# Row sums over the last axis, scaled by a constant multiplier

A Trainium2 kernel in Tile, and a series of changes to it. Each change is traced through the code, then its result is given.

The input is 16384 rows of 1024 floats. One head row per partition, seven blocks of 15 or 16 rows per partition and a last block of 16 rows per partition are loaded by DMAs that SP issues, the blocks through three rotating buffers. VectorE sums the blocks and multiplies by `mul`; ScalarE sums the head row, half of the seventh block and six rows of the last block with a scaled Copy that accumulates. The last row is cut in three, two parts of which land in `end`, and `final` adds the partial sums kept there. Each load has its own semaphore, `dve_done` and `act_done` count engine results, and SP issues each store after waits on those counts or on `summed_up`.

## The reference

~~~python
import numpy as np
def setup_inputs():
    batch, seq, dim = 32, 512, 1024
    return {
        "x": np.random.randn(batch, seq, dim).astype(np.float32),
        "multiplier": 0.5,
    }
def reference(x: np.ndarray, multiplier: float) -> np.ndarray:
    return (np.sum(x, axis=-1) * multiplier).astype(np.float32)
import numpy as _np_drawn
_drawn = setup_inputs
def setup_inputs():
    _np_drawn.random.seed(59236596)
    return _drawn()
~~~

## The kernel

This version passes the check below.

~~~python
from contextlib import ExitStack
import concourse.bass as bass
import concourse.tile as tile
from concourse import mybir
from concourse._compat import with_exitstack
@with_exitstack
def kernel_body(
    ctx: ExitStack,
    tc: tile.TileContext,
    x: bass.AP,
    multiplier: float,
    out: bass.AP,
):
    nc = tc.nc
    tc.close()
    tc.compile()
    nc.switch_body("work")
    P = nc.NUM_PARTITIONS
    fp32 = mybir.dt.float32
    ADD = mybir.AluOpType.add
    x_flat = x.flatten_outer_dims()
    N, D = x_flat.shape
    rows = N // P
    out_flat = out.rearrange("b s -> (b s)")
    mul = float(multiplier)
    B = 16
    n_blocks = rows // B
    assert N == P * rows and rows == n_blocks * B
    Q = 32
    sizes = [B - 1] + [B] * (n_blocks - 2)
    own = 1 + sum(sizes)
    x_rows = x_flat[P : P * own, :].rearrange("(p c) d -> p c d", p=P)
    x_last = x_flat[P * own : N, :].rearrange("(p c) d -> p c d", p=P)
    out_head = out_flat[0:P].rearrange("(q c) -> q c", c=Q)
    out_rows = out_flat[P : P * own].rearrange("(p c) -> p c", p=P)
    out_last = out_flat[P * own : N].rearrange("(p c) -> p c", p=P)
    def sbuf(name, *shape):
        return ctx.enter_context(nc.sbuf_tensor(name, list(shape), fp32)).ap()
    bufs = 3
    buf = [sbuf(f"xb{i}", P, B, D) for i in range(bufs)]
    sums = sbuf("sums", P, rows)
    res = sbuf("res", P, rows)
    head = sbuf("head", P, 1, D)
    column = sbuf("column", P, Q)
    row = sbuf("row", P, Q)
    cuts = [384, 736, D]
    at = 368
    end = sbuf("end", P, at + D - cuts[1])
    def sem(name):
        return nc.alloc_semaphore(name=name)
    dve_done = sem("dve_done")
    act_done = sem("act_done")
    counts = {"dve": 0, "act": 0}
    def marks(i, engine):
        s = dve_done if engine == "dve" else act_done
        i.then_inc(s, 1)
        counts[engine] += 1
        return counts[engine]
    def load(name, dst, src, free=None, behind=None):
        landed = sem(name)
        i = nc.sync.dma_start(out=dst, in_=src)
        if free is not None:
            i.wait_op(dve_done, free, "sem-ge")
        if behind is not None:
            i.wait_op(behind, 16, "sem-ge")
        i.then_inc(landed, 16)
        return landed
    def act_row(t, r, dst):
        return nc.scalar.activation(
            out=t[:, r, :],
            in_=t[:, r, :],
            func=mybir.ActivationFunctionType.Copy,
            scale=mul,
            accum_out=dst,
        )
    def dve_sum(row, dst, scale):
        mid = row.shape[-1] // 2
        return nc.vector.tensor_tensor_reduce(
            out=row[:, 0:mid],
            in0=row[:, 0:mid],
            in1=row[:, mid:],
            scale=scale,
            scalar=0.0,
            op0=ADD,
            op1=ADD,
            accum_out=dst,
        )
    landed_head = load("landed_head", head[:, 0, :], x_flat[0:P, :])
    cleared = marks(nc.vector.memset(column, 0.0), "dve")
    nc.scalar.wait_ge(landed_head, 16)
    nc.scalar.wait_ge(dve_done, cleared)
    summed = marks(act_row(head, 0, column[:, 0:1]), "act")
    turned = nc.vector.transpose(out=row, in_=column)
    turned.wait_op(act_done, summed, "sem-ge")
    marks(turned, "dve")
    freed = []
    blocks = []
    for b, n in enumerate(sizes):
        c0 = 1 + sum(sizes[:b])
        t = buf[b % bufs][:, 0:n, :]
        landed = load(
            f"landed{b}",
            t,
            x_rows[:, c0 - 1 : c0 - 1 + n, :],
            freed[b - bufs] if b >= bufs else None,
        )
        blocks.append(landed)
        h = n if b < n_blocks - 2 else n // 2
        nc.vector.wait_ge(landed, 16)
        done = marks(
            nc.vector.reduce_sum(
                out=sums[:, c0 : c0 + h], in_=t[:, 0:h, :], axis=mybir.AxisListType.X
            ),
            "dve",
        )
        freed.append(done)
        scaled = nc.vector.tensor_single_scalar(
            out=res[:, c0 : c0 + h],
            in_=sums[:, c0 : c0 + h],
            scalar=mul,
            op=mybir.AluOpType.mult,
        )
        scaled.wait_op(dve_done, done, "sem-ge")
        early_dve = marks(scaled, "dve")
        if h < n:
            nc.scalar.wait_ge(landed, 16)
            for r in range(h, n):
                i = act_row(t, r, res[:, c0 + r : c0 + r + 1])
            early_act = marks(i, "act")
    c0 = own
    t = buf[(n_blocks - 1) % bufs]
    nc.sync.wait_ge(dve_done, freed[n_blocks - 1 - bufs])
    flat = t.rearrange("p c d -> p (c d)")
    flat_last = x_last.rearrange("p c d -> p (c d)")
    bounds = [0, 10 * D, 14 * D, 15 * D + cuts[0]]
    landed = [
        load(f"landed_p{k}", flat[:, lo:hi], flat_last[:, lo:hi], free, behind)
        for k, (lo, hi, free, behind) in enumerate(
            zip(
                bounds[:-1],
                bounds[1:],
                (None, None, freed[n_blocks - 3]),
                (None, blocks[n_blocks - 3], None),
            )
        )
    ]
    landed_end = [
        load(f"landed_e{k}", end[:, to : to + hi - lo], x_last[:, B - 1, lo:hi], free, behind)
        for k, (to, lo, hi, free, behind) in enumerate(
            (
                (0, cuts[0], cuts[1], None, blocks[n_blocks - 2]),
                (at, cuts[1], D, freed[n_blocks - 2], None),
            )
        )
    ]
    nc.sync.wait_ge(dve_done, early_dve)
    early = nc.sync.dma_start(out=out_rows, in_=res[:, 1:own])
    early.wait_op(act_done, early_act, "sem-ge")
    early_stored = sem("early_stored")
    early.then_inc(early_stored, 16)
    first = nc.sync.dma_start(out=out_head, in_=row[0:P:Q, :])
    first_stored = sem("first_stored")
    first.then_inc(first_stored, 16)
    summed_up = sem("summed_up")
    on_act = {1, 4, 7, 9, 13, 14}
    for k, (lo, hi) in enumerate(((0, 10), (10, 14), (14, 15))):
        on = [r for r in range(lo, hi) if r in on_act]
        nc.scalar.wait_ge(landed[k], 16)
        for r in on:
            i = act_row(t, r, res[:, c0 + r : c0 + r + 1])
        if k == len(landed) - 1:
            i.then_inc(summed_up, 1)
        on = [r for r in range(lo, hi) if r not in on_act]
        nc.vector.wait_ge(landed[k], 16)
        for r in on:
            dve_sum(t[:, r, :], res[:, c0 + r : c0 + r + 1], mul)
    dve_sum(t[:, B - 1, 0 : cuts[0]], end[:, at - 2 : at - 1], 1.0)
    nc.vector.wait_ge(landed_end[0], 16)
    second = dve_sum(end[:, 0 : cuts[1] - cuts[0]], end[:, at - 1 : at], 1.0)
    second.then_inc(landed_end[1], 1)
    final = dve_sum(end[:, at - 2 :], res[:, rows - 1 : rows], mul)
    final.wait_op(landed_end[1], 17, "sem-ge")
    final.then_inc(summed_up, 1)
    store = nc.sync.dma_start(out=out_last, in_=res[:, own:])
    store.wait_op(summed_up, 2, "sem-ge")
    stored = sem("stored")
    store.then_inc(stored, 16)
    nc.sync.wait_ge(early_stored, 16)
    nc.sync.wait_ge(first_stored, 16)
    nc.sync.drain()
    nc.sync.wait_ge(stored, 16)
    def start_loads_at_entry(nc_):
        entry, *rest = nc_.main_func.blocks
        is_sp = lambda i: i.engine == mybir.EngineType.SP
        is_load = lambda i: type(i).__name__ == "InstDMACopy"
        for block in rest:
            body = list(block.instructions)
            own = [i for i in body if is_sp(i)]
            if not any(is_load(i) for i in own):
                continue
            lead = []
            for i in own:
                if not is_load(i) or i.sync_info.on_wait:
                    break
                lead.append(i)
            names = {i.name for i in lead}
            block.instructions = [i for i in body if i.name not in names]
            head = list(entry.instructions)
            at = next(
                k for k, i in enumerate(head) if is_sp(i) and type(i).__name__ == "InstDrain"
            )
            entry.instructions = head[:at] + lead + head[at:]
            return
    nc.at_finalize(start_loads_at_entry)
_INS = ['x', 'multiplier']
_OUTS = [((32, 512), 'float32')]
_NUMBERS = {'multiplier': 0.5}
def kernel(**inputs):
    import numpy as _np
    import concourse.bacc as _bacc
    import concourse.tile as _tile
    from concourse import mybir as _mybir
    from concourse.bass_utils import run_bass_kernel_spmd as _run
    nc = _bacc.Bacc("TRN2", target_bir_lowering=False, num_devices=1)
    arrays, args = {}, []
    for name in _INS:
        if name in _NUMBERS:
            args.append(_NUMBERS[name])
            continue
        a = _np.ascontiguousarray(inputs[name])
        if a.dtype.kind in "iu":
            a = a.astype(_np.int64)
        arrays[f"in_{name}_dram"] = a
        args.append(nc.dram_tensor(f"in_{name}_dram", a.shape, _mybir.dt.from_np(a.dtype), kind="ExternalInput").ap())
    for i, (shape, dtype) in enumerate(_OUTS):
        dt = _mybir.dt.from_np(_np.dtype(dtype))
        args.append(nc.dram_tensor(f"out_{i}_dram", shape, dt, kind="ExternalOutput").ap())
    with _tile.TileContext(nc) as tc:
        kernel_body(tc, *args)
    r = _run(nc, [arrays], core_ids=[0])
    got = tuple(r.results[0][f"out_{i}_dram"] for i in range(len(_OUTS)))
    return got[0]
~~~

## The check

Each version is built for the chip and then run in the instruction-level simulator with its race detector on. The run must end, and the outputs must be finite and agree with the reference within bounds. A version can fail by a data race (a PSUM bank conflict among them), a semaphore race, a deadlock, NaN or inf, wrong values, a read of memory that it has not written, or a refusal by the build. The simulator fills memory that was never written with NaN and refuses most reads of bytes that still belong to an earlier tile. Tile gives a tile its slot at its first write; tiles of one tag take their slots in the order in which the code first writes them, while other ready work may be reordered; a deadlock over slots is found when the kernel is built.

## Change 1, to the kernel above

~~~diff
--- before.py
+++ after.py
@@ -27,12 +27,14 @@
     n_blocks = rows // B
     assert N == P * rows and rows == n_blocks * B
     Q = 32
-    sizes = [B - 1] + [B] * (n_blocks - 2)
-    own = 1 + sum(sizes)
-    x_rows = x_flat[P : P * own, :].rearrange("(p c) d -> p c d", p=P)
+    H = 2
+    sizes = [B - H] + [B] * (n_blocks - 2)
+    own = H + sum(sizes)
+    x_head = x_flat[0 : P * H, :].rearrange("(p c) d -> p c d", p=P)
+    x_rows = x_flat[P * H : P * own, :].rearrange("(p c) d -> p c d", p=P)
     x_last = x_flat[P * own : N, :].rearrange("(p c) d -> p c d", p=P)
-    out_head = out_flat[0:P].rearrange("(q c) -> q c", c=Q)
-    out_rows = out_flat[P : P * own].rearrange("(p c) -> p c", p=P)
+    out_head = out_flat[0 : P * H].rearrange("(q c) -> q c", c=Q * H)
+    out_rows = out_flat[P * H : P * own].rearrange("(p c) -> p c", p=P)
     out_last = out_flat[P * own : N].rearrange("(p c) -> p c", p=P)
     def sbuf(name, *shape):
         return ctx.enter_context(nc.sbuf_tensor(name, list(shape), fp32)).ap()
@@ -40,9 +42,10 @@
     buf = [sbuf(f"xb{i}", P, B, D) for i in range(bufs)]
     sums = sbuf("sums", P, rows)
     res = sbuf("res", P, rows)
-    head = sbuf("head", P, 1, D)
-    column = sbuf("column", P, Q)
-    row = sbuf("row", P, Q)
+    head = sbuf("head", P, H, D)
+    columns = [sbuf(f"column{j}", P, Q) for j in range(H)]
+    turns = [sbuf(f"turn{j}", P, Q) for j in range(H)]
+    row = sbuf("row", P, Q, H)
     cuts = [384, 736, D]
     at = 368
     end = sbuf("end", P, at + D - cuts[1])
@@ -85,23 +88,29 @@
             op1=ADD,
             accum_out=dst,
         )
-    landed_head = load("landed_head", head[:, 0, :], x_flat[0:P, :])
-    cleared = marks(nc.vector.memset(column, 0.0), "dve")
+    landed_head = load("landed_head", head, x_head)
+    for column in columns:
+        cleared = marks(nc.vector.memset(column, 0.0), "dve")
     nc.scalar.wait_ge(landed_head, 16)
     nc.scalar.wait_ge(dve_done, cleared)
-    summed = marks(act_row(head, 0, column[:, 0:1]), "act")
-    turned = nc.vector.transpose(out=row, in_=column)
-    turned.wait_op(act_done, summed, "sem-ge")
-    marks(turned, "dve")
+    for j, column in enumerate(columns):
+        summed = marks(act_row(head, j, column[:, 0:1]), "act")
+    nc.vector.wait_ge(act_done, summed)
+    for column, turn in zip(columns, turns):
+        turned = marks(nc.vector.transpose(out=turn, in_=column), "dve")
+    for j, turn in enumerate(turns):
+        woven = nc.vector.tensor_copy(out=row[:, :, j], in_=turn)
+        woven.wait_op(dve_done, turned, "sem-ge")
+        marks(woven, "dve")
     freed = []
     blocks = []
     for b, n in enumerate(sizes):
-        c0 = 1 + sum(sizes[:b])
+        c0 = H + sum(sizes[:b])
         t = buf[b % bufs][:, 0:n, :]
         landed = load(
             f"landed{b}",
             t,
-            x_rows[:, c0 - 1 : c0 - 1 + n, :],
+            x_rows[:, c0 - H : c0 - H + n, :],
             freed[b - bufs] if b >= bufs else None,
         )
         blocks.append(landed)
@@ -154,7 +163,7 @@
         )
     ]
     nc.sync.wait_ge(dve_done, early_dve)
-    early = nc.sync.dma_start(out=out_rows, in_=res[:, 1:own])
+    early = nc.sync.dma_start(out=out_rows, in_=res[:, H:own])
     early.wait_op(act_done, early_act, "sem-ge")
     early_stored = sem("early_stored")
     early.then_inc(early_stored, 16)
~~~

The change gives the head block two rows per partition, sums each into its own column, transposes both columns and interleaves them in `row`. Two things are to be checked: whether the store's source `row[0:P:Q, :]`, now with three axes, matches `out_head` in shape and element order, and whether each `woven` copy runs after the transpose it reads and before the store that reads `row`.

`row` is `[P, Q, H]`, 128 × 32 × 2, so `row[0:P:Q, :]` takes partitions 0, 32, 64 and 96 with 64 adjacent values each. `out_head` is 4 × 64, also 256 elements. `x_head` puts rows 2p and 2p+1 on partition p, and ScalarE leaves their sums, scaled by `mul`, in column 0 of `columns[0]` and `columns[1]`. The VectorE transpose works on 32 × 32 blocks, so `turns[j]` on partition 32q holds at position k the sum of row 64q + 2k + j. `row[:, :, j]` places it at offset 2k + j, which is `out_head[q, 2k + j]`.

On `dve_done` the memsets make 1 and 2, the transposes 3 and 4, the copies 5 and 6. `turned` ends at 4 and both `woven` copies wait for 4, so both transposes are complete. The seven blocks add two each, so `early_dve` is 20, the total ever made. SP waits for 20 ahead of `first`; that needs every increment, both copies included, so the store reads a finished `row`.

Verdict: it passes the check.

Result: the version passed the check.

## Change 2, to the kernel above

~~~diff
--- before.py
+++ after.py
@@ -56,14 +56,18 @@
         i.then_inc(s, 1)
         counts[engine] += 1
         return counts[engine]
-    def load(name, dst, src, free=None, behind=None):
+    def load(name, dst, src, free=None, behind=None, groups=(P,)):
         landed = sem(name)
-        i = nc.sync.dma_start(out=dst, in_=src)
-        if free is not None:
-            i.wait_op(dve_done, free, "sem-ge")
-        if behind is not None:
-            i.wait_op(behind, 16, "sem-ge")
-        i.then_inc(landed, 16)
+        p0 = 0
+        for n in groups:
+            i = nc.sync.dma_start(out=dst[p0 : p0 + n], in_=src[p0 : p0 + n])
+            if free is not None and p0 == 0:
+                i.wait_op(dve_done, free, "sem-ge")
+            if behind is not None and p0 == 0:
+                i.wait_op(behind, 16, "sem-ge")
+            i.then_inc(landed, 16)
+            p0 += n
+        assert p0 == P
         return landed
     def act_row(t, r, dst):
         return nc.scalar.activation(
@@ -133,23 +137,33 @@
     flat = t.rearrange("p c d -> p (c d)")
     flat_last = x_last.rearrange("p c d -> p (c d)")
     bounds = [0, 10 * D, 14 * D, 15 * D + cuts[0]]
+    groups = ((P,), (P,), (P,))
     landed = [
-        load(f"landed_p{k}", flat[:, lo:hi], flat_last[:, lo:hi], free, behind)
-        for k, (lo, hi, free, behind) in enumerate(
+        load(f"landed_p{k}", flat[:, lo:hi], flat_last[:, lo:hi], free, behind, parts)
+        for k, (lo, hi, free, behind, parts) in enumerate(
             zip(
                 bounds[:-1],
                 bounds[1:],
                 (None, None, freed[n_blocks - 3]),
                 (None, blocks[n_blocks - 3], None),
+                groups,
             )
         )
     ]
+    groups_end = (112, 8, 8)
     landed_end = [
-        load(f"landed_e{k}", end[:, to : to + hi - lo], x_last[:, B - 1, lo:hi], free, behind)
-        for k, (to, lo, hi, free, behind) in enumerate(
+        load(
+            f"landed_e{k}",
+            end[:, to : to + hi - lo],
+            x_last[:, B - 1, lo:hi],
+            free,
+            behind,
+            parts,
+        )
+        for k, (to, lo, hi, free, behind, parts) in enumerate(
             (
-                (0, cuts[0], cuts[1], None, blocks[n_blocks - 2]),
-                (at, cuts[1], D, freed[n_blocks - 2], None),
+                (0, cuts[0], cuts[1], None, blocks[n_blocks - 2], groups_end),
+                (at, cuts[1], D, freed[n_blocks - 2], None, (P,)),
             )
         )
     ]
@@ -165,17 +179,17 @@
     on_act = {1, 4, 7, 9, 13, 14}
     for k, (lo, hi) in enumerate(((0, 10), (10, 14), (14, 15))):
         on = [r for r in range(lo, hi) if r in on_act]
-        nc.scalar.wait_ge(landed[k], 16)
+        nc.scalar.wait_ge(landed[k], 16 * len(groups[k]))
         for r in on:
             i = act_row(t, r, res[:, c0 + r : c0 + r + 1])
         if k == len(landed) - 1:
             i.then_inc(summed_up, 1)
         on = [r for r in range(lo, hi) if r not in on_act]
-        nc.vector.wait_ge(landed[k], 16)
+        nc.vector.wait_ge(landed[k], 16 * len(groups[k]))
         for r in on:
             dve_sum(t[:, r, :], res[:, c0 + r : c0 + r + 1], mul)
     dve_sum(t[:, B - 1, 0 : cuts[0]], end[:, at - 2 : at - 1], 1.0)
-    nc.vector.wait_ge(landed_end[0], 16)
+    nc.vector.wait_ge(landed_end[0], 16 * len(groups_end))
     second = dve_sum(end[:, 0 : cuts[1] - cuts[0]], end[:, at - 1 : at], 1.0)
     second.then_inc(landed_end[1], 1)
     final = dve_sum(end[:, at - 2 :], res[:, rows - 1 : rows], mul)
~~~

The change lets `load` split a transfer by partition groups on one semaphore, and splits the first `end` load into 112, 8 and 8 partitions. Two things are to be checked: whether the wait on `landed_end[0]` is met only once all three pieces have landed, and whether the pieces after the first, which carry no wait of their own, may safely write `end` when they issue.

`landed_e0` is incremented by the three transfers of `groups_end = (112, 8, 8)`, 16 each, and by no other instruction, so its total is 48. VectorE waits for `16 * len(groups_end)`, which is 48. Every increment of every piece is needed for that, so behind the wait partitions 0–111, 112–119 and 120–127 have all landed, the 128 that `second` reads. Each `landed[k]` has one group, and its waits ask for 16 × 1 against one load of 16.

The test `p0 == 0` leaves the wait on `blocks[n_blocks - 2]` to the first piece. The other two write `end[112:120, 0:352]` and `end[120:128, 0:352]`, because `cuts[1] - cuts[0]` is 352. No earlier instruction reads or writes those bytes: the `landed_e1` load fills columns 368 to 655, and the partial sums sit in columns 366 and 367. `second` touches columns 0 to 351 only behind the wait for 48. The three pieces cover disjoint partitions, so the unguarded writes overlap nothing.

Verdict: it passes the check.

Result: the version passed the check.

## Change 3, on top of change 2

~~~diff
--- before.py
+++ after.py
@@ -189,7 +189,7 @@
         for r in on:
             dve_sum(t[:, r, :], res[:, c0 + r : c0 + r + 1], mul)
     dve_sum(t[:, B - 1, 0 : cuts[0]], end[:, at - 2 : at - 1], 1.0)
-    nc.vector.wait_ge(landed_end[0], 16 * len(groups_end))
+    nc.vector.wait_ge(landed_end[0], 16)
     second = dve_sum(end[:, 0 : cuts[1] - cuts[0]], end[:, at - 1 : at], 1.0)
     second.then_inc(landed_end[1], 1)
     final = dve_sum(end[:, at - 2 :], res[:, rows - 1 : rows], mul)
~~~

The change lowers VectorE's wait on `landed_end[0]` from 48 to 16, while three loads still increment that semaphore by 16 each. Two things are to be checked: whether a value of 16 on `landed_end[0]` guarantees that all 128 partitions read by `second` have landed, and whether any other wait ahead of `second` orders it after the two 8-partition pieces.

With `groups_end = (112, 8, 8)`, `load` issues three transfers that each run `i.then_inc(landed, 16)` on `landed_e0`, 48 in all. `second` reads `end[:, 0 : cuts[1] - cuts[0]]` on all 128 partitions. The DMA page of the Trainium skill says that a transfer from SP uses k engines, k dividing the slowest dimension, and that the sequencer adds the other 16 − k at once, without waiting for data. Here 112 partitions give k = 16 and 8 partitions give k = 8. A value of 16 may therefore be the first piece complete, or 8 + 8 from the two small pieces with no byte landed, or a mixture. It does not say which piece arrived.

Ahead of `second`, the last block's code has VectorE wait on `landed[0]` to `landed[2]`, semaphores of other loads that SP issued earlier. Those loads were issued before the pieces, so they say nothing about the pieces. The wait for 17 on `landed_end[1]` belongs to `final`, after `second`. The wait on `landed_end[0]` races, and `second` can read partitions 112–127 unwritten.

Verdict: it fails with a semaphore race.

Result: the version failed with a semaphore race.

~~~text
SemaphoreRace: DVE (I-160) waits for semaphore $113 landed_e0 >= 16, which can be met by SP (I-130) (incremented it to 16) and also by SP (I-132) (incremented it to 48): on hardware the wait may pass after either.
~~~

## Change 4, to the kernel above

~~~diff
--- before.py
+++ after.py
@@ -144,14 +144,29 @@
             )
         )
     ]
+    K, F = 8, 4
+    cut = P - K * F
+    def load_end(name, to, lo, hi, free, behind):
+        landed = load(
+            name,
+            end[0:cut, to : to + hi - lo],
+            x_last[0:cut, B - 1, lo:hi],
+            free,
+            behind,
+        )
+        nc.sync.dma_start(
+            out=end[cut:P, to : to + hi - lo].rearrange("(f k) c -> k f c", k=K),
+            in_=x_last[cut:P, B - 1, lo:hi].rearrange("(f k) c -> k f c", k=K),
+        ).then_inc(landed, 16)
+        return landed
     landed_end = [
-        load(f"landed_e{k}", end[:, to : to + hi - lo], x_last[:, B - 1, lo:hi], free, behind)
-        for k, (to, lo, hi, free, behind) in enumerate(
-            (
-                (0, cuts[0], cuts[1], None, blocks[n_blocks - 2]),
-                (at, cuts[1], D, freed[n_blocks - 2], None),
-            )
-        )
+        load_end("landed_e0", 0, cuts[0], cuts[1], None, blocks[n_blocks - 2]),
+        load(
+            "landed_e1",
+            end[:, at : at + D - cuts[1]],
+            x_last[:, B - 1, cuts[1] : D],
+            freed[n_blocks - 2],
+        ),
     ]
     nc.sync.wait_ge(dve_done, early_dve)
     early = nc.sync.dma_start(out=out_rows, in_=res[:, 1:own])
@@ -175,7 +190,7 @@
         for r in on:
             dve_sum(t[:, r, :], res[:, c0 + r : c0 + r + 1], mul)
     dve_sum(t[:, B - 1, 0 : cuts[0]], end[:, at - 2 : at - 1], 1.0)
-    nc.vector.wait_ge(landed_end[0], 16)
+    nc.vector.wait_ge(landed_end[0], 32)
     second = dve_sum(end[:, 0 : cuts[1] - cuts[0]], end[:, at - 1 : at], 1.0)
     second.then_inc(landed_end[1], 1)
     final = dve_sum(end[:, at - 2 :], res[:, rows - 1 : rows], mul)
~~~

The change splits the first `end` load into partitions 0 to 95 and a second transfer of the last 32, rearranged as `k f c`, and waits for 32. Two things are to be checked: whether the rearranged destination, whose `f` axis steps whole partitions, writes each source row to its own partition of `end`, and whether 32 on `landed_end[0]` implies both transfers have landed.

`K, F = 8, 4` gives `cut` = 96, and the second transfer's destination is `end[cut:P, to : to + hi - lo]`, 32 partitions of an SBUF tensor. `.rearrange("(f k) c -> k f c", k=K)` splits that partition axis in two: `k` steps one partition and becomes dimension 0, while `f` steps 8 partitions and becomes dimension 1. The DMA page of the Trainium skill says that an SBUF-side transfer takes the partition from dimension 0 alone, and that later steps are applied inside that partition's row. An axis `f` that moves to other partitions is thus no legal view of `end`. The same rearrange on `x_last` is harmless, because DRAM is addressed flat. The SBUF rearrange is evaluated while `load_end("landed_e0", ...)` traces its `dma_start`, and `rearrange` itself refuses to move the partitions of an SBUF tensor into a later axis, so building stops at the `out=` argument.

The semaphore count is in order: 16 from `load` and 16 from the second transfer make 32, the full total that VectorE asks for. That wait is never emitted, since the rearrange across partitions comes earlier in the code and is refused.

Verdict: the build refuses it.

Result: the version was refused by the build.

~~~text
AssertionError: Cannot rearrange SBTensorHandle or PSumTensorHandle across different partitions
  line 254, in kernel: kernel_body(tc, *args)
  line 163, in kernel_body: load_end("landed_e0", 0, cuts[0], cuts[1], None, blocks[n_blocks - 2]),
  line 158, in load_end: out=end[cut:P, to : to + hi - lo].rearrange("(f k) c -> k f c", k=K),
~~~

## Change 5, on top of change 2

~~~diff
--- before.py
+++ after.py
@@ -185,11 +185,11 @@
         if k == len(landed) - 1:
             i.then_inc(summed_up, 1)
         on = [r for r in range(lo, hi) if r not in on_act]
-        nc.vector.wait_ge(landed[k], 16 * len(groups[k]))
+        nc.vector.wait_ge(landed[k], 16)
         for r in on:
             dve_sum(t[:, r, :], res[:, c0 + r : c0 + r + 1], mul)
     dve_sum(t[:, B - 1, 0 : cuts[0]], end[:, at - 2 : at - 1], 1.0)
-    nc.vector.wait_ge(landed_end[0], 16 * len(groups_end))
+    nc.vector.wait_ge(landed_end[0], 32)
     second = dve_sum(end[:, 0 : cuts[1] - cuts[0]], end[:, at - 1 : at], 1.0)
     second.then_inc(landed_end[1], 1)
     final = dve_sum(end[:, at - 2 :], res[:, rows - 1 : rows], mul)
~~~

The change sets VectorE's wait on each `landed[k]` to a literal 16 and its wait on `landed_end[0]` to 32 instead of 48. Two things are to be checked: whether 32 on `landed_end[0]` guarantees that all three partition groups read by `second` have landed, and whether 16 on each `landed[k]` is the full count of the loads that increment it.

Three transfers add to `landed_e0`, for 112, 8 and 8 partitions, 16 each, 48 in total. VectorE now goes on at 32, while `second` reads columns 0 to 351 of `end` on all 128 partitions. Two complete pieces already make 32. By the DMA page of the Trainium skill, a transfer from SP on k engines has the other 16 − k added at once by the sequencer; 8 partitions give k = 8. So the first piece's 16 plus 8 and 8 from the small pieces also reach 32, before any byte of partitions 112–127 is confirmed. Several sets of increments meet the wait, and no other wait in front of `second` concerns these pieces. The wait is a semaphore race, and `second` may add bytes that have not landed.

The literal 16 on `landed[k]` changes no value: `groups` is `((P,), (P,), (P,))`, each `landed[k]` has one transfer of 16, and ScalarE's `16 * len(groups[k])` is 16 as well. Those waits remain full counts, so only the wait on `landed_end[0]` is short, by 16.

Verdict: it fails with a semaphore race.

Result: the version failed with a semaphore race.

~~~text
SemaphoreRace: DVE (I-160) waits for semaphore $113 landed_e0 >= 32, which can be met by SP (I-130) (incremented it to 16), SP (I-131) (incremented it to 32) and also by SP (I-131) (incremented it to 32), SP (I-132) (incremented it to 48): on hardware the wait may pass after either.
~~~
